# A change to a kernel

A Trainium2 kernel in raw Bass. Each change is traced through the code before it is run; then its result is given, and at the end why.

## The inputs

From the reference program:

~~~python
D_MODEL = 1024
BATCH = 1
SEQ = 256
DEPTH = 2
PLE_DIM = 256
HEAD_DIM = 128
MIX_WIDTH = D_MODEL
N_HEADS_A = MIX_WIDTH // (2 * HEAD_DIM)
A_QK_DIM = HEAD_DIM // 2
A_V_DIM = HEAD_DIM
N_HEADS_B = MIX_WIDTH // (2 * HEAD_DIM)
N_HEADS_C = MIX_WIDTH // HEAD_DIM
ROPE_THETA = 500000.0
ROPE_FRACTION = 4
QBLK = 128
DILATED_PATTERNS = ((128, 1), (512, 4), (2048, 16))
FORGET_BIAS_INIT = 2.0
RMS_EPS = 1e-6
N_EVEN = (DEPTH + 1) // 2
N_ODD = DEPTH // 2
A_QK_WIDTH = N_HEADS_A * 2 * A_QK_DIM
A_V_WIDTH = N_HEADS_A * A_V_DIM
B_WIDTH = N_HEADS_B * HEAD_DIM
EVEN_IN = 2 * A_QK_WIDTH + A_V_WIDTH + 3 * B_WIDTH + N_HEADS_B + MIX_WIDTH
ODD_IN = 4 * MIX_WIDTH
GRID_W = 64
CTX_LEN = 256
HEAD_DIM_2 = 64
A_HEADS = (D_MODEL // HEAD_DIM_2) // 2
A_KV_HEADS = 2
A_WIDTH = A_HEADS * HEAD_DIM_2
B_HEADS = (D_MODEL // HEAD_DIM_2) // 2
B_WIDTH_2 = B_HEADS * HEAD_DIM_2
DECAY_LORA = 64
ICLR_LORA = 64
GATE_LORA = 128
C_HEADS = D_MODEL // HEAD_DIM_2
C_KV_HEADS = 4
def setup_inputs(seed=0):
    out = dict(first_inputs(seed))
    for name, value in second_inputs(seed + 1).items():
        if name != "x":
            out[name + "_2"] = value
    return out
def setup_inputs(seed=0):
    import zlib
    import numpy as np
    out = dict(_drawn_inputs(seed))
    spreads = {}
    factors = {'norm_g': 4.308,
     'b_forget': 64.0,
     'qn_a': 8.0,
     'kn_a': 8.0,
     'qn_b': 8.0,
     'kn_b': 8.0,
     'lam_q1': 8.0,
     'lam_q2': 2.767,
     'subln_g': 8.0,
     'qn_c': 8.0,
     'kn_c': 8.0,
     'b_mod_2': 11.476,
     'q_gain_2': 64.0,
     'k_gain_2': 64.0,
     'rwkv_w2_2': 5.659,
     'rwkv_a0_2': 3.381,
     'rwkv_a2_2': 2.744,
     'rwkv_k_k_2': 64.0,
     'rwkv_k_a_2': 59.576,
     'rwkv_gn_w_2': 64.0,
     'rwkv_gn_b_2': 64.0,
     'sink_2': 177.449,
     'ctx_2': 5.187,
     'c_ctx_2': 5.608,
     'ffn_in_2': 4.73,
     'ffn_out_2': 4.756,
     'rwkv_r_k_2': 8.0,
     'odd_w_in_2': 8.0,
     'odd_w_out_2': 8.0}
    for name, (base, spread) in spreads.items():
        noise = np.random.default_rng([zlib.crc32(name.encode()), seed]).standard_normal(out[name].shape)
        drawn = base * np.exp(spread * noise) if base else spread * noise
        out[name] = __import__('jax').numpy.asarray(drawn.astype(out[name].dtype))
    for name, factor in factors.items():
        out[name] = (out[name] * factor).astype(out[name].dtype)
    return out
~~~

## The kernel

This version passes the check below. Parts that the changes do not touch are left out, as marked.

~~~python
from contextlib import ExitStack
import numpy as np
import concourse.bass as bass
from concourse import mybir
ALU = mybir.AluOpType
ACT = mybir.ActivationFunctionType
F32 = mybir.dt.float32
F32R = mybir.dt.float32r
I32 = mybir.dt.int32
AX_X = mybir.AxisListType.X
P = 128
D = 1024
KC = D // P
SEQ = 256
CTX = 256
TOK = SEQ + CTX
COLS = 256
TILE = KC * COLS
RING = 3
BANKS = 8
# ... lines 21 to 26 left out
WARM, WARM_PARTED = 9, 5
# ... lines 28 to 31 left out
D_FF = 2816
FFC = D_FF // P
C = 64
# ... lines 35 to 40 left out
LEVELS = 6
LATE_FROM, LATE_OVER, OUT_FROM = 1, 57, 95
FF_IN_PAIRS = FFC // 2
ADDED = 5
class Unit:
    def __init__(self, scores, parts, outs, dst, bufs, mask=None, mask_at=0, extra=0, minus=False):
        self.scores, self.parts, self.outs, self.dst, self.bufs = scores, parts, outs, dst, bufs
# ... lines 48 to 70 left out
    pair = np.zeros((P, P))
# ... lines 72 to 145 left out
    for layer in range(2):
# ... lines 147 to 177 left out
        self.slot, self.taken = 0, 0
# ... lines 179 to 184 left out
FF_OUT_PARTS = [(0, 8), (8, 8), (16, 6)]
# ... lines 186 to 191 left out
    halves = [("v", tile, m, j) for j, tile in enumerate(mixer["v"]) for m in range(2)]
# ... lines 193 to 260 left out
        self.flat, self.tok, self.gain, self.dim, self.scale, self.rope = flat, tok, gain, dim, scale, rope
# ... lines 262 to 273 left out
        for kind, tile, m, _ in mixer_halves(layer):
# ... lines 275 to 297 left out
    return kind in ("split", "mixed") and tok == TOK
# ... lines 299 to 301 left out
    return which in ((0, 6), (1, 0))
# ... lines 303 to 306 left out
        self.kind, self.tile, self.m, self.k0, self.nk, self.c = kind, tile, m, k0, nk, c
def ffn_halves(order, n):
    halves = []
    for at, (name, which, j) in enumerate(order):
# ... lines 311 to 318 left out
    halves = []
# ... lines 320 to 333 left out
    halves = [Half(kind, order.index((name, 0, tile)), m, 0, KC, c) for kind, tile, m, c in mixer_halves(layer)[DIRECT:]]
    for kind, at in (("out", order.index((out, 0, 0))), ("gate", order.index(("w_gate", layer, 0)))):
# ... lines 336 to 343 left out
    def next(self):
        self.n += 1
        return (self.n - 1) % BANKS, (self.n - 1) // BANKS
# ... lines 347 to 350 left out
        before = self.seen.get(name, 0)
        self.seen[name] = before + more
        return before
def build(nc, ins, out):
    order = weight_order()
    with ExitStack() as ctx:
        def sb(name, shape, dt=F32, stack=ctx):
            return stack.enter_context(nc.sbuf_tensor(name, shape, dt))
        sems = {}
        def sem(name):
            if name not in sems:
                sems[name] = ctx.enter_context(nc.semaphore(name))
            return sems[name]
        psum = [ctx.enter_context(nc.psum_tensor(f"bank{b}", [P, 512], F32)) for b in range(BANKS)]
        bank_full = [sem(f"bank_full{b}") for b in range(BANKS)]
        bank_free = [sem(f"bank_free{b}") for b in range(BANKS)]
# ... lines 367 to 378 left out
        modv = sb("modv", [P, 2, 9, KC, 2])
# ... lines 380 to 436 left out
        ph5 = phase("ffn", {n: ([P, k, TOK], F32R) for n, k in (("x_hi", KC), ("x_lo", KC), ("h_hi", FFC), ("h_lo", FFC))})
        chunks_of = phase("ffn_in", {"below": f(2 * KC + FFC, TOK), "scaled": f(KC, TOK)})
        ffn_gate, ffn_hidden = sq2, rs2
        squares_of = [sq2[:, 0, :], sq2[:, 1, :], rs2[:, 0, :], rs2[:, 1, :]]
        squares = [squares_of[0]] + [squares_of[1 + (c - 1) % 3] for c in range(1, KC)]
        halves_of = [ffn_halves(order, n) for n in range(4)]
# ... lines 443 to 453 left out
        def last_half(n):
            s = n % LAST_SPLITS
            return [ph5[name][:, 4 * s:4 * s + 4, SEQ:TOK].rearrange("p c (k m) -> p c k m", m=P) for name in ("h_hi", "h_lo")]
# ... lines 457 to 749 left out
        def _(pe):
# ... lines 751 to 758 left out
            def take_bank():
                b, use = turns.next()
                if use:
                    pe.wait_ge(bank_free[b], use)
                return psum[b], bank_full[b]
# ... lines 764 to 774 left out
            def release_tile(product=None):
                done_tiles[0] += 1
                last_product[0] = turns.n - 1 if product is None else product
            def first(mm):
                if done_tiles[0]:
                    mm.then_inc(sem("tile_used"), done_tiles[0])
                    done_tiles[0] = 0
# ... lines 782 to 798 left out
            def sum_squares(c, parts, counted=None):
                if c == 0:
                    sums[:] = [take_bank() for _ in parts]
                    sums_base[0] = tally("squares", counted or KC - 1 + len(parts))
                if c < ADDED:
                    return
                if c == ADDED:
                    pe.wait_ge(sem("square_added"), tally("square_added", ADDED) + ADDED)
                else:
                    pe.wait_ge(sem("squares"), sums_base[0] + c + 1)
                for t, cols in enumerate(parts):
                    bank, full = sums[t]
                    if c == KC - 1 and t:
                        pe.wait_ge(sem("squares"), sums_base[0] + KC + 1)
                    mm = pe.matmul(bank[:, 0:cols.stop - cols.start], ones, squares[0 if c == ADDED else c][:, cols],
                                   start=c == ADDED, stop=c == KC - 1)
                    if c == KC - 1:
                        mm.then_inc(full, 1)
            sums, sums_base = [], [0]
            def keep_busy(bank, times=WARM):
                for _ in range(times):
                    pe.matmul(bank[:, 0:3 * P], ident, base[:, 0:3 * P], start=True, stop=True)
# ... lines 821 to 830 left out
            def wait_normed(kc, later=0):
                pe.wait_ge(sem("normed"), tally.seen.get("normed", 0) - KC * (1 + later) + kc + 1)
# ... lines 833 to 840 left out
                    pe.wait_ge(sem("w_split"), b_w + c + 1)
# ... lines 842 to 858 left out
                            mm.then_inc(sem("w_used"), 1)
# ... lines 860 to 867 left out
                pe.wait_ge(sem("w_split"), out_base[0] + c + 1)
# ... lines 869 to 882 left out
                    mm.then_inc(sem("w_used"), 1)
# ... lines 884 to 899 left out
                def enter(c):
                    h = parts_out[c]
                    pe.wait_ge(sem("w_split"), out_base[0] + c + 1)
                    tile_no[0] = h.tile + 1
                    if h.m == 1:
                        release_tile()
                def products(c, t, kc, begins):
                    high, low = mixed_half(0)(c)
                    bank = to[c - KC + 2][t]
                    hi, lo = ph2["x_hi"][:, kc, halves[t]], ph2["x_lo"][:, kc, halves[t]]
                    mm = pe.matmul(bank, high[:, kc, :], hi, start=begins, stop=False, skip_group_check=True)
                    if t == 0 and kc == 0:
                        first(mm)
                    mm = pe.matmul(bank, high[:, kc, :], lo, start=False, stop=False, skip_group_check=True)
                    if kc == 0 and t == c - KC + 2:
                        mm.then_inc(sem("w_used"), 1)
                    return pe.matmul(bank, low[:, kc, :], hi, start=False, stop=kc == KC - 1, skip_group_check=True)
# ... lines 917 to 957 left out
                    pe.wait_ge(sem("w_split"), b_w + 1)
# ... lines 959 to 972 left out
                            mm.then_inc(sem("w_used"), 1)
# ... lines 974 to 990 left out
                                    pe.wait_ge(sem("w_split"), b_w + 2)
# ... lines 992 to 996 left out
                    pe.wait_ge(sem("w_split"), b_w + n + 1)
# ... lines 998 to 1011 left out
                            mm.then_inc(sem("w_used"), 1)
# ... lines 1013 to 1112 left out
            def attention_pairs(us):
# ... lines 1114 to 1116 left out
                def step(i):
                    if i < n:
                        two = us[2 * i:2 * i + 2]
                        taken = [take_bank() for _ in two]
                        at = 0
                        for k, (_, _, width, _) in enumerate(two[0].scores):
                            for u, (bank, full) in zip(two, taken):
                                lhs, rhs, _, _ = u.scores[k]
# ... lines 1125 to 1159 left out
                pe.wait_ge(sem("w_split"), first_base[0] + n + 1)
# ... lines 1161 to 1173 left out
                        mm.then_inc(sem("w_used"), 1)
                    mm = pe.matmul(bank[:, 0:SEQ], low[:, kc, :], x_hi[:, kc, :], start=False, stop=kc == KC - 1)
                mm.then_inc(full, 1)
            def mixer(layer):
# ... lines 1178 to 1180 left out
                taken = {}
# ... lines 1182 to 1210 left out
                for what, i in mixer_order(layer):
# ... lines 1212 to 1217 left out
                    elif what == "unit":
# ... lines 1219 to 1223 left out
                        if i == 3:
                            b, use = taken["v"]
                            pe.wait_ge(bank_free[b], use + 1)
                        scores(i)
            def leave(layer):
# ... lines 1229 to 1231 left out
                for c in range(KC):
                    bank, full = take_bank()
                    for kc in range(2):
                        mm = pe.matmul(bank[:, 0:SEQ], ple[:, kc, c * P:(c + 1) * P], pin[:, kc, :],
                                       start=kc == 0, stop=kc == 1)
                        if kc == 0:
                            first(mm)
                    mm.then_inc(full, 1)
                release_tile()
# ... lines 1241 to 1243 left out
                    pe.wait_ge(sem("sums_split"), KC * layer + kc + 1)
                at = len(halves_first[layer]) - 2 * KC
                for c in range(KC):
                    split_products(layer, at + c, *o_parts, c == 0 and wait_output)
                for c in range(KC):
                    split_products(layer, at + KC + c, ph1["x_hi"], ph1["x_lo"], c == 0 and wait_sum)
                    if c == 2:
# ... lines 1251 to 1257 stand in the diff
                def parts(n, kc):
                    return (t[:, kc // 2, kc % 2, :] if last_ffn else t[:, kc, :] for t in (last_half(n) if last_ffn else split_half(n)))
                next_parts = token_parts(tok, (layer, which) != (1, 1))
                begun = 2 if last_ffn else EARLY
                entry = deferred((layer, 6 * which))
                lags = LAGS_ENTRY if entry else (0, 0, 0) if last_ffn else LAGS_LATE
                taken = [take_bank() for _ in range(2)]
                def enter(n):
                    if n == 2:
                        taken.append(take_bank())
                    pe.wait_ge(sem("w_split"), b_w + n + 1)
                    tile_no[0] = halves[n].tile + 1
                    if n == 1:
                        release_tile()
                def chunk(n, t, cols, kc):
                    begins, ends = t == 0 and kc == 0, cols.stop == tok and kc == KC - 1
                    if begins:
                        enter(n)
                    bank, full = taken[n]
                    hi, lo = ph5["x_hi"][:, kc, cols], ph5["x_lo"][:, kc, cols]
                    w_high, w_low = parts(n, kc)
                    mm = pe.matmul(bank[:, cols], w_high, hi, start=begins, stop=False, skip_group_check=True)
                    if begins:
                        first(mm)
                    mm = pe.matmul(bank[:, cols], w_high, lo, start=False, stop=False, skip_group_check=True)
                    if n and ends:
                        mm.then_inc(sem("w_used"), 1)
# ... lines 1285 to 1300 left out
                ends = ends_by_tokens(layer, which)
                counted = KC + 2 if ends else None
                for n, h in enumerate(halves):
                    if n < begun or (ends and h.kind == "out" and h.c >= KC - 2):
                        continue
                    pe.wait_ge(sem("w_split"), b_w + n + 1)
# ... lines 1307 to 1318 left out
                    summing = h.kind == "out" and h.k0 + h.nk == FFC and h.m == 1 and h.c > 1
# ... lines 1320 to 1323 left out
                    for kc in range(h.nk):
# ... lines 1325 to 1327 left out
                        w_high, w_low = parts(n, kc)
                        if h.kind == "out":
                            hi, lo, last = ph5["h_hi"][:, k, 0:tok], ph5["h_lo"][:, k, 0:tok], k == FFC - 1
                            if h.c == 0:
                                pe.wait_ge(sem("hidden"), b_h + k + 1)
                        else:
                            hi, lo, last = ph5["x_hi"][:, kc, 0:tok], ph5["x_lo"][:, kc, 0:tok], kc == KC - 1
# ... lines 1335 to 1339 left out
                            mm.then_inc(sem("w_used"), 1)
# ... lines 1341 to 1348 left out
                    pe.wait_ge(sem("w_split"), b_w + n + 1)
# ... lines 1350 to 1352 left out
                def products(n, t, kc, used):
                    h = halves[n]
                    k, bank, cols = h.k0 + kc, to[h.m][t], next_parts[t]
                    w_high, w_low = parts(n, kc)
                    mm = pe.matmul(bank, w_high, ph5["h_hi"][:, k, cols], start=k == 0 and (t == 0 or h.m == 0), stop=False, skip_group_check=True)
                    if t == 0 and kc == 0:
                        first(mm)
                    mm = pe.matmul(bank, w_high, ph5["h_lo"][:, k, cols], start=False, stop=False, skip_group_check=True)
                    if used and kc == 0:
                        mm.then_inc(sem("w_used"), 1)
                    return pe.matmul(bank, w_low, ph5["h_hi"][:, k, cols], start=False, stop=k == FFC - 1, skip_group_check=True)
# ... lines 1364 to 1369 left out
                nk = halves[end - 1].nk
# ... lines 1371 to 1385 left out
            def recurrence():
# ... lines 1387 to 1413 left out
                def small(product, h, c):
                    bank, lhs, rhs, swapped, part = product
# ... lines 1416 to 1428 left out
                def step(what, i, *more):
# ... lines 1430 to 1470 left out
                    if what == "products":
                        k, nth = more
                        if k == 0:
                            near, pair, far = (take_bank() for _ in range(3))
                            for g in range(4):
                                for c in range(2):
                                    rows = [by_head(nth ^ d) for d in range(2)]
# ... lines 1478 to 1487 left out
                        taken = [take_bank() for d in range(2)]
# ... lines 1489 to 1605 left out
        def _(act):
# ... lines 1607 to 1609 left out
            def link(ins):
                chain[0] += 1
                ins.then_inc(sem("act_step"), 1)
                act.wait_ge(sem("act_step"), chain[0])
            def full_bank():
                b, use = turns.next()
                act.wait_ge(bank_full[b], use + 1)
                return psum[b], bank_free[b]
            def wait_read(free):
                act.wait_ge(free, (turns.n - 1) // BANKS + 1)
# ... lines 1620 to 1645 left out
                nc.scalar.activation(ph2["x_hi"][:, kc, 0:tok], ph2["o"][:, kc, 0:tok], ACT.Copy).then_inc(sem("o_hi_ready"), 1)
# ... lines 1647 to 1779 left out
            def take_sums(parts):
                sums[:] = [turns.next() for _ in parts]
# ... lines 1782 to 1834 left out
                    act.wait_ge(sem("w_used"), used + n - slots + 1)
# ... lines 1836 to 1840 left out
                    act.wait_ge(sem("w_used"), used + n - LAST_SPLITS + 1)
                nc.scalar.activation(last_half(n)[0][:, 0:h.nk // 2], raw_last(h), ACT.Copy).then_inc(sem("w_hi_ready"), 1)
            def norm_stage(kind, which, tok, summed):
# ... lines 1844 to 1865 left out
                if kind in ("split", "mixed"):
# ... lines 1867 to 1869 left out
                    x_hi = (ph5 if kind == "split" else mixed[layer])["x_hi"]
                    for n in range(KC * len(by_token)):
                        kc, part = n % KC, by_token[n // KC]
# ... lines 1873 to 1904 left out
            def attention(us):
# ... lines 1906 to 1908 left out
                def step(i):
# ... lines 1910 to 1928 left out
                    if i >= 3:
# ... lines 1930 to 1932 left out
                        p0, dv, _ = u.outs[0]
# ... lines 1934 to 1937 left out
            def attention_pairs(us):
# ... lines 1939 to 1941 left out
                def step(i):
                    taken = [turns.next() for _ in range(2)] if i < n else []
# ... lines 1944 to 1969 left out
            def mixer(layer):
# ... lines 1971 to 2008 left out
                def silu():
# ... lines 2010 to 2012 left out
                    for h in raw:
                        c = halves[h][3]
                        nc.scalar.activation(ph1["z"][:, c, :], ph1["z"][:, c, :], ACT.Silu).then_inc(sem("z_ready"), 1)
# ... lines 2016 to 2028 left out
            def leave(layer):
                b_u, b_x = tally("gate_used", KC), tally("x_embedded", KC)
                at = len(halves_first[layer]) - 2 * KC
                for g in range(KC // 2):
                    act.wait_ge(sem("gated"), KC // 2 * layer + g + 1)
                    nc.scalar.activation(o_parts[0][:, 2 * g:2 * g + 2, :], ph1["o"][:, 2 * g:2 * g + 2, :],
                                         ACT.Copy).then_inc(sem("outputs_hi"), 1)
                for c in range(KC):
                    bank, free = full_bank()
                    nc.scalar.activation(hn[:, c, 0:SEQ], bank[:, 0:SEQ], ACT.Copy).then_inc(free, 1)
                def sum_high(c):
                    b, use = came[c]
                    act.wait_ge(bank_free[b], use + 1)
                    nc.scalar.activation(ph1["x_hi"][:, c, :], x[:, c, 0:SEQ], ACT.Copy).then_inc(sem("sums_hi"), 1)
# ... lines 2043 to 2050 left out
                def embedded(c):
# ... lines 2052 to 2059 left out
                    if c == KC - 1:
                        added[0] += ADDED
                for c in range(KC):
                    if c == 3:
                        take_sums(token_parts(SEQ, layer))
                    if c + 2 < KC:
                        first_weight(layer, at + KC + c + 2)
                    bank, free = full_bank()
                    if c >= 2:
                        act.wait_ge(sem("gate_used"), b_u + c - 1)
                    nc.scalar.activation(ph1["gate"][:, c % 2, :], bank[:, 0:SEQ], ACT.Sigmoid).then_inc(free, 1)
                    if c == KC - 1:
                        exp_and_ln()
                    if c:
                        embedded(c - 1)
                embedded(KC - 1)
            def ffn(layer, which, tok):
# ... lines 2077 to 2082 stand in the diff
                pair_of = {}
                ends = ends_by_tokens(layer, which)
                next_parts = token_parts(tok, (layer, which) != (1, 1))
                for n, h in enumerate(halves):
                    if layer == 1 and which == 1:
                        for k in range(EARLY if n == 0 else n + AHEAD, min(n + AHEAD + 1, len(halves))):
                            split_high_last(halves, k, b_u)
                    elif n == 0:
                        split_high(halves, EARLY, b_u)
# ... lines 2092 to 2115 stand in the diff
                    if n and before.kind == "out" and before.k0 + before.nk == FFC and not (ends and before.c >= KC - 2):
                        updated(before)
                if (layer, which) in ((0, 0), (0, 1)):
                    act.wait_ge(sem("w_used"), b_u + len(halves) - 2)
                if (layer, which) == (0, 0):
                    split_high(parts_of[0], 0, 0, mixed_half(0), 0)
                if (layer, which) == (0, 1):
                    for n in range(EARLY):
                        split_high(halves_of[2 * layer + which + 1], n, 0)
                if ends:
# ... lines 2126 to 2133 left out
            def recurrence():
                def tokens_of_v(t):
                    bank, free = full_bank()
                    nc.scalar.activation(ph3["vt"][:, t, :], bank[:, :], ACT.Copy).then_inc(free, 1)
                    wait_read(free)
                    act.nop().then_inc(sem("vt_ready"), 1)
# ... lines 2140 to 2158 left out
                def step(d, what, i, *more):
                    halves, way = wkv_halves(d), scan[d]
                    if what == "tokens":
                        if i >= 2:
                            act.wait_ge(sem(f"state_ready{d}"), 1 + 2 * (i - 1))
                        for dst in (way["ktok"][i % 2], way["btok"][i % 2]):
                            bank, free = full_bank()
                            nc.scalar.activation(dst, bank[:, :], ACT.Copy).then_inc(free, 1)
                            wait_read(free)
                        act.nop().then_inc(sem(f"tok_ready{d}"), 1)
                    elif what == "products" and more[0] == 0:
# ... lines 2170 to 2174 left out
                        if d == 0:
                            nc.scalar.activation(way["nt"][:, cols], bank[:, 0:256], ACT.Copy).then_inc(sem("nt_ready0"), 1)
                        else:
                            pair = bank[:, :].rearrange("p (n t) -> p n t", n=2)
                            nc.scalar.activation(ph3["temps"][:, 0:2, cols], pair, ACT.Copy).then_inc(free, 1)
# ... lines 2180 to 2246 left out
        def _(dve):
# ... lines 2248 to 2250 left out
            def link(ins):
                chain[0] += 1
                ins.then_inc(sem("dve_step"), 1)
                dve.wait_ge(sem("dve_step"), chain[0])
            def full_bank():
                b, use = turns.next()
                dve.wait_ge(bank_full[b], use + 1)
                return psum[b], bank_free[b]
            def wait_read(free):
                dve.wait_ge(free, (turns.n - 1) // BANKS + 1)
# ... lines 2261 to 2305 left out
            def take_sums(parts):
                sums[:] = [turns.next() for _ in parts]
# ... lines 2308 to 2345 left out
                                ALU.subtract).then_inc(sem("w_split"), 1)
# ... lines 2347 to 2353 left out
                                ALU.subtract).then_inc(sem("w_split"), 1)
# ... lines 2355 to 2378 left out
                    V.tensor_tensor(to["x_lo"][:, kc, cols], scaled[:, kc, cols], to["x_hi"][:, kc, cols].bitcast(F32),
                                    ALU.subtract).then_inc(sem("normed"), 1)
# ... lines 2381 to 2425 left out
                V.tensor_tensor(ph2["x_lo"][:, kc, 0:tok], ph2["o"][:, kc, 0:tok], ph2["x_hi"][:, kc, 0:tok].bitcast(F32),
                                ALU.subtract).then_inc(sem("o_split"), 1)
# ... lines 2428 to 2484 left out
            def bonus_in(hf):
                cols = half_cols[hf]
                for m in range(4):
                    last = V.scalar_tensor_tensor(bonus_of[hf][:, m, :], ph3["r"][:, m, cols], param("r_k", m), ph3["k"][:, m, cols],
# ... lines 2489 to 2551 left out
            def gated_add(bank, free, layer, v, c, parts):
                for k in range(parts[-1].stop // SEQ):
                    cols = slice(k * SEQ, (k + 1) * SEQ)
                    last = V.scalar_tensor_tensor(x[:, c, cols], bank[:, cols], modv[:, layer, v, c, k:k + 1],
# ... lines 2556 to 2585 left out
            def attention(us):
# ... lines 2587 to 2589 left out
                def largest(i):
                    if i < n:
# ... lines 2592 to 2594 left out
                        if u.mask is not None:
                            part = src[:, :, u.mask_at:u.mask_at + u.mask.shape[2]]
# ... lines 2597 to 2623 left out
            def attention_pairs(us):
                n = len(us) // 2
                lag, read, slots = PAIR_LAG, {}, 2 * PAIR_LAG + 2
                def largest(i):
                    read[i] = []
                    for e in range(2):
                        u = us[2 * i + e]
                        bank, _ = full_bank()
                        read[i].append(((turns.n - 1) % BANKS, (turns.n - 1) // BANKS))
                        src = bank[:, 0:u.width].rearrange("p (k w) -> p k w", k=u.parts)
                        if u.mask is not None:
                            part = src[:, :, u.mask_at:u.mask_at + u.mask.shape[2]]
# ... lines 2636 to 2666 left out
            def mixer(layer):
# ... lines 2668 to 2677 left out
                def products(h):
                    kind, _, m, _ = halves[h]
                    if kind != "heads":
                        if m == 0:
                            beside[0] = side.take()
                        if beside[0] is not None:
                            modulate(beside[0], [2 * m, 2 * m + 1], ph1["products"])
                def rope_tables():
                    magic = 1.5 * 2 ** 23
                    two_pi = 2 * np.pi
                    hi = float(np.float32(6.28125))
                    mid = float(np.float32(np.round((two_pi - hi) * 2 ** 20) / 2 ** 20))
                    lo = float(two_pi - hi - mid)
# ... lines 2691 to 2731 left out
                for g in range(KC // 2):
                    if 25 + 2 * g <= SILU_AFTER[layer]:
                        dve.wait_ge(sem("z_ready"), b_z + 2 * g + 2)
                    else:
# ... lines 2736 to 2738 left out
                        dve.wait_ge(bank_free[b], use + 1)
                    b, use = came_out[last_unit[g]]
                    dve.wait_ge(bank_free[b], use + 1)
                    o, z = (ph1[name][:, 2 * g:2 * g + 2, :] for name in ("o", "z"))
                    V.tensor_tensor(o, o, z, ALU.mult).then_inc(sem("gated"), 1)
            def leave(layer):
                b_u, b_x = tally("gate_used", KC), tally("x_embedded", KC)
                beside = [None]
                def products(c):
                    if c % 2 == 0:
                        beside[0] = side.take()
                    if beside[0] is not None:
                        modulate(beside[0], [2 * (c % 2), 2 * (c % 2) + 1], ph1["products"])
# ... lines 2752 to 2758 left out
                    V.tensor_tensor(ph1["x_lo"][:, c, :], x[:, c, 0:SEQ], ph1["x_hi"][:, c, :].bitcast(F32),
                                    ALU.subtract).then_inc(sem("sums_split"), 1)
                held = [turns.next() for c in range(KC)]
                for c in range(KC):
                    split_low(halves_first[layer], at + c + 2, first_half)
                    bank, free = full_bank()
                    V.tensor_tensor(x[:, c, 0:SEQ], bank[:, 0:SEQ], x[:, c, 0:SEQ], ALU.add).then_inc(free, 1)
                    if c:
                        sum_low(c - 1)
                    products(c)
                sum_low(KC - 1)
                for c in range(KC):
                    if c == 3:
                        take_sums(token_parts(SEQ, layer))
# ... lines 2773 to 2776 left out
                    for b, use in (held[c], turns.next()):
                        dve.wait_ge(bank_free[b], use + 1)
                    V.tensor_tensor(hn[:, c, 0:SEQ], hn[:, c, 0:SEQ], ph1["gate"][:, c % 2, :], ALU.mult).then_inc(sem("gate_used"), 1)
                    dve.wait_ge(sem("gate_used"), b_u + c + 1)
                    V.tensor_tensor(hn[:, c, 0:SEQ], hn[:, c, 0:SEQ], x[:, c, 0:SEQ], ALU.add).then_inc(sem("x_embedded"), 1)
                    products(c)
                dve.wait_ge(sem("x_embedded"), b_x + KC)
                for c in range(0, KC, 4):
                    link(V.tensor_copy(x[:, c:c + 4, 0:SEQ], hn[:, c:c + 4, 0:SEQ]))
            def ffn(layer, which, tok):
                halves = halves_of[2 * layer + which]
# ... lines 2788 to 2793 stand in the diff
                                    ph5["h_hi"][:, c, 0:tok].bitcast(F32), ALU.subtract).then_inc(sem("hidden"), 1)
                for n, h in enumerate(halves):
                    if layer == 1 and which == 1:
                        for k in range(EARLY if n == 0 else n + AHEAD, min(n + AHEAD + 1, len(halves))):
                            split_low_last(halves, k)
                    elif n == 0:
                        split_low(halves, EARLY)
# ... lines 2801 to 2803 left out
                    if h.kind == "out" and h.k0 == 0 and 1 <= h.c - 2 <= ADDED:
                        add_square(h.c - 2, tok, KC + 2 if ends else KC - 1 + len(next_parts))
                    before = halves[n - 1] if n else h
                    if n and before.kind == "up":
                        hidden_low(before.c)
                    if h.kind != "up" and h.m == 0:
# ... lines 2810 to 2817 stand in the diff
                        V.tensor_tensor(ffn_hidden[:, h.c % 2, 0:tok], bank[:, 0:tok], ffn_gate[:, h.c % 2, 0:tok],
                                        ALU.mult).then_inc(sem("product_ready"), 1)
                        dve.wait_ge(sem("product_ready"), b_p + h.c + 1)
# ... lines 2821 to 2833 stand in the diff
                            dve.wait_ge(bank_full[b], use + 1)
                            gated_add(psum[b], bank_free[b], layer, 2 if which == 0 else 8, h.c, next_parts)
                if ends:
                    last_gate["at"] = layer, 2 if which == 0 else 8
                    if (layer, which) == (0, 1):
                        split_low(halves_of[2], 0)
                    first_updates([2] if (layer, which) == (0, 1) else [])
            def recurrence():
                def two(t):
                    return t.rearrange("p (k t) -> p k t", k=2)
                def bonus(hf):
                    for g in range(2):
                        v = ph3["v"][:, 2 * g:2 * g + 2, half_cols[hf]]
                        bank, free = full_bank()
                        V.tensor_tensor(v, two(bank[:, :]), v, ALU.mult).then_inc(free, 1)
                def read(what, hf, g):
                    pick = (slice(None), slice(2 * g, 2 * g + 2), half_cols[hf])
                    y = y_sum[pick]
                    if what == "centre":
                        if g == 0:
                            dve.nop().then_inc(sem("y_ready"), 1)
                        bank, free = full_bank()
                        V.scalar_tensor_tensor(y, two(bank[:, :]), -1.0 / 64, y, ALU.mult, ALU.add).then_inc(free, 1)
                        wait_read(free)
                        dve.nop().then_inc(sem("centred"), 1)
                    elif what == "square":
                        mean(root_v[g], TOK, 1.0 / 64, GN_EPS)
                    elif what == "normed":
                        refine(root_r[g], root_v[g])
                        link(V.tensor_tensor(y, y, two(root_r[g]), ALU.mult))
                        dve.nop().then_inc(sem("y_scaled"), 1)
# ... lines 2865 to 2869 left out
                for d in range(2):
                    link(V.memset(scan[d]["state"][:, 0], 0.0))
                    dve.nop().then_inc(sem(f"state_ready{d}"), 1)
# ... lines 2873 to 2875 left out
                def update(i, kind, d, lvl):
                    inverse = kind == "inverse"
                    parity = d if inverse else 1 - d
                    part = blocks(scan[d]["m"] if inverse else scan[d]["mt"][i % 2], lvl, parity)
                    bank, free = full_bank()
                    link(V.tensor_tensor(part, part, blocks(bank[:, :], lvl, parity), ALU.subtract))
                    dve.nop().then_inc(free, 1)
                    dve.nop().then_inc(sem(f"m_ready{d}" if inverse else f"mt_ready{d}"), 1)
                def step(d, what, i, *more):
# ... lines 2885 to 2889 left out
                    elif what == "products":
# ... lines 2891 to 2907 left out
                        else:
                            parts = (((way["kkt"], LEVELS + 1), (way["rkt"], LEVELS + 2)), ((way["rbt"], LEVELS + 2),))[k - 1]
                            for n, (dst, mask) in enumerate(parts):
                                last = V.tensor_tensor(four(dst[i % 2][:, cols]), four(bank[:, 256 * n:256 * n + 256]),
# ... lines 2912 to 2980 left out
def _tile(w, k0, nk, j):
    out = np.zeros((P, KC, COLS), np.float32)
    part = w[k0 * P:(k0 + nk) * P, j * COLS:(j + 1) * COLS]
# ... lines 2984 to 2989 left out
def _lay_out(i):
# ... lines 2991 to 3005 left out
    for n, (name, a, j) in enumerate(order):
# ... lines 3007 to 3012 left out
        elif name == "ffn_out":
            k0, nk = FF_OUT_PARTS[j[0]]
# ... lines 3015 to 3064 left out
~~~

## The check

Each version is built for the chip and then run in the instruction-level simulator with its race detector on. The run must end, and the outputs must be finite and agree with the reference within bounds. A version can fail by a data race, a semaphore race, a deadlock, NaN or inf, wrong values, a read of memory that it has not written, or a refusal by the build. The simulator fills memory that was never written with NaN and refuses most reads of bytes that still belong to an earlier tile.

## Change 1, to the kernel above

~~~diff
--- before.py
+++ after.py
@@ -1251,7 +1251,64 @@
                         sum_squares(0, token_parts(SEQ, layer))
                 for c in range(ADDED, KC):
                     sum_squares(c, token_parts(SEQ, layer))
+            def ffn_by_rows(tok):
+                halves = halves_of[3]
+                b_h, b_w = tally("hidden", FFC), tally("w_split", len(halves))
+                parts = [slice(0, tok)]
+                def two_banks():
+                    return [take_bank() for _ in range(2)]
+                def enter(n):
+                    pe.wait_ge(sem("w_split"), b_w + n + 1)
+                    tile_no[0] = halves[n].tile + 1
+                    if halves[n].m == 1:
+                        release_tile()
+                def products(n, kc, to, hi, lo, begins, ends):
+                    w_high, w_low = (t[:, kc // 2, kc % 2, :] for t in last_half(n))
+                    for k, (w, part) in enumerate(((w_high, hi), (w_high, lo), (w_low, hi))):
+                        for g, (bank, full) in enumerate(to):
+                            rows = slice(g * C, (g + 1) * C)
+                            mm = pe.matmul(bank[:, 0:tok], w[rows, :], part[rows, :], start=begins and k == 0, stop=ends and k == 2)
+                            if kc == 0 and k == 0 and g == 0:
+                                first(mm)
+                            if kc == 0 and k == 1 and g == 1 and n > 0:
+                                mm.then_inc(sem("w_used"), 1)
+                            if ends and k == 2:
+                                mm.then_inc(full, 1)
+                taken = [two_banks() for _ in range(2)]
+                keep_busy(taken[0][0][0], WARM)
+                for kc in range(KC):
+                    wait_normed(kc)
+                    for n in range(2):
+                        if kc == 0:
+                            enter(n)
+                        products(n, kc, taken[n], ph5["x_hi"][:, kc, 0:tok], ph5["x_lo"][:, kc, 0:tok], kc == 0, kc == KC - 1)
+                for n, h in enumerate(halves):
+                    if n < 2:
+                        continue
+                    enter(n)
+                    if h.kind != "out":
+                        to = two_banks()
+                        for kc in range(KC):
+                            products(n, kc, to, ph5["x_hi"][:, kc, 0:tok], ph5["x_lo"][:, kc, 0:tok], kc == 0, kc == KC - 1)
+                        continue
+                    if h.k0 == 0 and h.m == 0:
+                        pair = [two_banks(), two_banks()]
+                        if h.c == KC - 2:
+                            sum_squares(0, parts)
+                    summing = h.k0 + h.nk == FFC and h.m == 1
+                    if summing and h.c == KC - 1:
+                        sum_squares(ADDED, parts)
+                    for kc in range(h.nk):
+                        k = h.k0 + kc
+                        if summing and h.c == KC - 1 and kc == h.nk - 2:
+                            sum_squares(KC - 2, parts)
+                        if h.c == 0:
+                            pe.wait_ge(sem("hidden"), b_h + k + 1)
+                        products(n, kc, pair[h.m], ph5["h_hi"][:, k, 0:tok], ph5["h_lo"][:, k, 0:tok], k == 0, k == FFC - 1)
+                sum_squares(KC - 1, parts)
             def ffn(layer, which, tok):
+                if (layer, which) == (1, 1):
+                    return ffn_by_rows(tok)
                 halves = halves_of[2 * layer + which]
                 b_h, b_w = tally("hidden", FFC), tally("w_split", len(halves))
                 last_ffn = layer == 1 and which == 1
@@ -2077,6 +2134,13 @@
                 halves = halves_of[2 * layer + which]
                 b_g, b_p, b_u = tally("gate_ready", FFC), tally("product_ready", FFC), tally("w_used", len(halves) - 1)
                 other_table()
+                by_rows = (layer, which) == (1, 1)
+                def upper_rows(to, tok):
+                    bank, free = full_bank()
+                    nc.scalar.activation(to, bank[:, 0:tok], ACT.Copy).then_inc(free, 1)
+                    wait_read(free)
+                    act.nop().then_inc(sem("rows_copied"), 1)
+                    turns.next()
                 act.wait_ge(sem("normed"), tally.seen["normed"])
                 def updated(h):
                     square(h.c, next_parts, pair_of[h.c // 2][h.m])
@@ -2092,24 +2156,37 @@
                         split_high(halves, EARLY + 1, b_u)
                     elif EARLY + 1 < n + 1 < len(halves):
                         split_high(halves, n + 1, b_u)
-                    if h.kind == "gate":
+                    if h.kind == "gate" and by_rows:
+                        upper_rows(ffn_gate[:, h.c % 2, SEQ:TOK], tok)
+                        act.wait_ge(sem("gate_summed"), h.c + 1)
+                        nc.scalar.activation(ffn_gate[:, h.c % 2, 0:tok], ffn_gate[:, h.c % 2, SEQ:TOK],
+                                             ACT.Silu).then_inc(sem("gate_ready"), 1)
+                    elif h.kind == "gate":
                         bank, free = full_bank()
                         nc.scalar.activation(ffn_gate[:, h.c % 2, 0:tok], bank[:, 0:tok], ACT.Silu).then_inc(sem("gate_ready"), 1)
                         act.wait_ge(sem("gate_ready"), b_g + h.c + 1)
                         act.nop().then_inc(free, 1)
                     elif h.kind == "up":
-                        turns.next()
+                        if by_rows:
+                            upper_rows(ffn_hidden[:, h.c % 2, SEQ:TOK], tok)
+                        else:
+                            turns.next()
                         act.wait_ge(sem("product_ready"), b_p + h.c + 1)
                         nc.scalar.activation(ph5["h_hi"][:, h.c, 0:tok], ffn_hidden[:, h.c % 2, 0:tok],
                                              ACT.Copy).then_inc(sem("hidden_hi"), 1)
                     else:
                         if h.k0 == 0 and h.m == 0:
-                            if h.c == 4:
+                            if h.c == 4 and not by_rows:
                                 take_sums(next_parts)
                             if h.c == KC - 2:
                                 exp_and_ln()
                             if h.c == KC - 2 and ends:
                                 last_came[KC - 2], last_came["later"], last_came[KC - 1] = turns.next(), turns.next(), turns.next()
+                            elif by_rows:
+                                four = [turns.next() for _ in range(4)]
+                                pair_of[h.c // 2] = [four[1], four[3]]
+                                if h.c == KC - 2:
+                                    take_sums(next_parts)
                             else:
                                 pair_of[h.c // 2] = [turns.next(), turns.next()]
                     before = halves[n - 1]
@@ -2788,6 +2865,13 @@
                 next_parts = token_parts(tok, (layer, which) != (1, 1))
                 ends = ends_by_tokens(layer, which)
                 b_g, b_p, b_h = tally("gate_ready", FFC), tally("product_ready", FFC), tally("hidden_hi", FFC)
+                by_rows = (layer, which) == (1, 1)
+                def lower_rows(to, n, tok):
+                    turns.next()
+                    bank, free = full_bank()
+                    dve.wait_ge(sem("rows_copied"), n + 1)
+                    link(V.tensor_tensor(to, to, bank[:, 0:tok], ALU.add))
+                    dve.nop().then_inc(free, 1)
                 def hidden_low(c):
                     dve.wait_ge(sem("hidden_hi"), b_h + c + 1)
                     V.tensor_tensor(ph5["h_lo"][:, c, 0:tok], ffn_hidden[:, c % 2, 0:tok],
@@ -2810,8 +2894,16 @@
                         t = side.take()
                     if t is not None:
                         modulate(t, [2 * h.m, 2 * h.m + 1] if h.kind == "out" else [2 * (h.kind == "up") + h.m])
-                    if h.kind == "gate":
+                    if h.kind == "gate" and by_rows:
+                        lower_rows(ffn_gate[:, h.c % 2, SEQ:TOK], n, tok)
+                        dve.nop().then_inc(sem("gate_summed"), 1)
+                    elif h.kind == "gate":
                         turns.next()
+                    elif h.kind == "up" and by_rows:
+                        lower_rows(ffn_hidden[:, h.c % 2, SEQ:TOK], n, tok)
+                        dve.wait_ge(sem("gate_ready"), b_g + h.c + 1)
+                        V.tensor_tensor(ffn_hidden[:, h.c % 2, 0:tok], ffn_hidden[:, h.c % 2, SEQ:TOK], ffn_gate[:, h.c % 2, 0:tok],
+                                        ALU.mult).then_inc(sem("product_ready"), 1)
                     elif h.kind == "up":
                         bank, free = full_bank()
                         dve.wait_ge(sem("gate_ready"), b_g + h.c + 1)
@@ -2821,13 +2913,25 @@
                         dve.nop().then_inc(free, 1)
                     else:
                         if h.k0 == 0 and h.m == 0:
-                            if h.c == 4:
+                            if h.c == 4 and not by_rows:
                                 take_sums(next_parts)
                             if h.c == KC - 2 and ends:
                                 last_came[KC - 2], last_came["later"], last_came[KC - 1] = turns.next(), turns.next(), turns.next()
+                            elif by_rows:
+                                four = [turns.next() for _ in range(4)]
+                                pair = [four[0:2], four[2:4]]
+                                if h.c == KC - 2:
+                                    take_sums(next_parts)
                             else:
                                 pair = [turns.next(), turns.next()]
-                        if h.k0 + h.nk == FFC and not (ends and h.c >= KC - 2):
+                        if h.k0 + h.nk == FFC and by_rows:
+                            cols = slice(0, tok)
+                            for b, use in pair[h.m]:
+                                dve.wait_ge(bank_full[b], use + 1)
+                                link(V.scalar_tensor_tensor(x[:, h.c, cols], psum[b][:, cols], modv[:, layer, 8, h.c, 0:1],
+                                                            x[:, h.c, cols], ALU.mult, ALU.add))
+                                dve.nop().then_inc(bank_free[b], 1)
+                        elif h.k0 + h.nk == FFC and not (ends and h.c >= KC - 2):
                             b, use = pair[h.m]
                             if h.c == KC - 1 and (layer, which) == (0, 0):
                                 split_low(parts_of[0], 0, mixed_half(0))
~~~

### Trace

1. The diff, hunk by hunk.
- PE: new `ffn_by_rows(tok)` for (1, 1). It makes two 64-row products per weight into two banks, with new placements of `w_used` and `sum_squares`.
- PE: `ffn` returns through it.
- ACT: `upper_rows` copies a bank to SBUF and increments `rows_copied`.
- ACT: gate and up use columns `SEQ:TOK` of `ffn_gate` (sq2) and `ffn_hidden` (rs2). Out takes `four` turns, and `take_sums` moves from c=4 to c=6.
- DVE: `lower_rows` adds the second bank.
- DVE: gate increments `gate_summed`, and up multiplies out of `SEQ:TOK`.
- DVE: out takes four turns, updates `x` twice per chunk and moves `take_sums`.

2. Do the three engines count banks alike? PE takes two per gate or up half. ACT does `full_bank()` and later `turns.next()`. DVE does `turns.next()` and then `full_bank()`. Each moves by two, ACT reading the first bank and DVE the second. For out at c = 0, 2, 4, 6, PE takes `[two_banks(), two_banks()]`; ACT and DVE take four turns. At c = 6 PE takes one more in `sum_squares(0, parts)` after the pair; ACT and DVE call `take_sums(next_parts)` after `four`. The counts agree if `token_parts(tok, False)` has one part. Its body is left out, and so is that of `ends_by_tokens`, whose false branch (1, 1) has to take. The printed lines do not contradict either.

3. Is every bank freed exactly once per use? The first gate/up bank is freed by the ACT copy. The second is freed by `dve.nop().then_inc(free, 1)` after `link`, so the read has completed. Each out bank is freed once, inside `for b, use in pair[h.m]`. A sequencer nop alone would not show completion, but `link` waits on the engine instruction's own increment. `wait_read(free)` does the same for `rows_copied`: it runs before the second `turns.next()`, so its turn number is still the copied bank's.

4. Semaphore values. `rows_copied` rises once per gate/up half in order: 1 after half 0, 3 after half 2, 88 after the last of 88 halves. DVE waits `n + 1`, and all gate/up halves stand before the out halves. `gate_summed` rises once per gate, and ACT waits `h.c + 1`. `gate_ready`, `product_ready` and `hidden_hi` still rise FFC times each.

5. Buffer reuse in `SEQ:TOK`. Gate c=0: ACT writes slot 0, DVE adds after `rows_copied`, ACT reads it after `gate_summed`. At c=2 ACT writes slot 0 again. Before that it passed up 0, where `product_ready` followed DVE's `gate_ready` wait, so the Silu read is complete. That wait also orders DVE's read of `ffn_gate[0, 0:tok]` before the next Silu write. For `ffn_hidden`, the upper copy at c+2 follows ACT's `product_ready` wait for c, which covers the multiply's read. DVE's write of `0:tok` at c+2 follows `hidden_low(c)` with linked instructions between, and that call waited for `hidden_hi`. At entry ACT waits for all of `normed`, so the norm's use of sq2 and rs2 is over.

6. Is the product legal? `w[rows, :]` and `part[rows, :]` start at partition 0 or 64, the same for both operands. The Trainium skill (PSUM page) warns that different row tiles must not write one bank at once. Row group 0 always writes the first bank of `to` and group 1 the second, so they never meet in one bank. Each bank gets its own `start` at `begins and k == 0` and `stop` at `ends and k == 2`. `keep_busy` writes `taken[0][0][0]` before that start, over all rows, and is its own closed group. DVE's add has one PSUM input and one SBUF input; the ACT copy writes SBUF.

7. `w_used`: does it still mean that half n-1 is finished? For n ≥ 2 the increment is on the second product's g=1 at kc=0, after all of half n-1. For n=1 the loop is interleaved: at kc=0 half 1 increments while half 0 still has kc = 1..7 to read. The replaced line used `if n and ends`, at the last kc. So the value 1 arrives too early. Who acts on it? The split of half `LAST_SPLITS` into slot 0 waits `used + n - LAST_SPLITS + 1`, which is used + 1. Nothing else reuses slot 0 sooner.

8. When is that split issued? ACT issues split k at iteration k - `AHEAD`. The tops of the loops run `range(EARLY if n == 0 else n + AHEAD, ...)`. If `AHEAD` is below `LAST_SPLITS`, the split comes at iteration 1 or later. By then ACT has waited for half 0's first `bank_full` and for `gate_summed`, which DVE gives only after the second bank is full. Both increments sit on half 0's last products. DVE's low split at iteration 1 likewise follows `lower_rows` for half 0. MATMULs complete in program order by the tensor engine page, so slot 0 has been read. Only `AHEAD >= LAST_SPLITS` would expose it. Both constants are left out; a split at iteration 0 that waits for a used slot before reading the first bank would be an odd choice. The total of `w_used` stays `len(halves) - 1`, and the value 2 already implies half 0.

9. Is x complete for the first products? `wait_normed(kc)` waits for `seen - KC + kc + 1`. If the norm runs by token parts (`n // KC` selects the part), this is the last part's chunk, so the earlier part's columns are done too. The full width is covered.

10. Out stage at c = 7. `pair_of` holds `four[1]` and `four[3]`, the second bank of each chunk. DVE frees it only after both linked adds, so ACT squares a finished `x`. `sum_squares(ADDED)` in the last half waits for `square_added`. DVE's `add_square(5)` comes at c=7, k0=0, four halves earlier. `sum_squares(6)` waits for base+7, given after DVE's update at half L-1, whose bank is already full. `sum_squares(7)` comes after the last stop. Its start/stop run is 5, 6, 7 as before.

11. Could the sum bank deadlock? At c=6 it reuses the bank of `four[0]` at c=4, freed at half n6-2. DVE there needs the split of n6-2+`AHEAD`, hence `w_used` of n6-1+`AHEAD`-`LAST_SPLITS`, while PE has given n6-1. This does not block. ACT waiting on DVE for `gate_summed` is also safe, as its high split is issued at the top of the same iteration.

12. `tile_used` and `hidden`: `enter` releases a tile at m=1, and `first(mm)` reports it at kc=0 of that half. PE waits for `hidden` in all halves with c=0, and c=1 halves of the same k0 follow them. `k0 == 0` starts and `k == 21` ends each group.

13. Weighing. The one real weakening is the early `w_used` at n=1, possible only under unseen constants; with `AHEAD` below `LAST_SPLITS` the `bank_full` waits of half 0 close it. If it opened, it would be a data race on slot 0. Next come the unseen `token_parts` and `ends_by_tokens`. The riskiest new access is ACT's split over slot 0, closed by `act.wait_ge(sem("gate_summed"), h.c + 1)`. The forecast is a pass.

Verdict before the run: it passes the check (chance of passing: 75 in 100).

### Result

The version passed the check. It also gave the right result on a Trainium2 chip.

## Why change 1 passed

A near version deadlocked:

~~~text
DeadlockException: Deadlock detected!
simulate(): machine quiescent with 42 timeline(s) still parked — deadlock:
  core 0 I-18821: parked on SemWait { wait: SyncWait { sync_type: semaphore, id: 114, ant_name: Some("bank_free6"), wait_mode: sem_ge_imm, wait_value: Some(122), wait_reg: None }, receive_overhead_ns: 29 }
  core 0 I-1
~~~

From that version to this one (the hunks that bear on the fault; 5 others are left out):

~~~diff
--- before.py
+++ after.py
@@ -1294,7 +1294,7 @@
                     if h.k0 == 0 and h.m == 0:
                         pair = [two_banks(), two_banks()]
+                        if h.c == KC - 2:
+                            sum_squares(0, parts)
                     summing = h.k0 + h.nk == FFC and h.m == 1
-                    if summing and h.c == 3:
-                        sum_squares(0, parts)
                     if summing and h.c == KC - 1:
                         sum_squares(ADDED, parts)
@@ -2171,5 +2177,5 @@
                     else:
                         if h.k0 == 0 and h.m == 0:
-                            if h.c == 4:
+                            if h.c == 4 and not by_rows:
                                 take_sums(next_parts)
                             if h.c == KC - 2:
@@ -2180,4 +2186,6 @@
                                 four = [turns.next() for _ in range(4)]
                                 pair_of[h.c // 2] = [four[1], four[3]]
+                                if h.c == KC - 2:
+                                    take_sums(next_parts)
                             else:
                                 pair_of[h.c // 2] = [turns.next(), turns.next()]
@@ -2910,5 +2914,5 @@
                     else:
                         if h.k0 == 0 and h.m == 0:
-                            if h.c == 4:
+                            if h.c == 4 and not by_rows:
                                 take_sums(next_parts)
                             if h.c == KC - 2 and ends:
@@ -2917,4 +2921,6 @@
                                 four = [turns.next() for _ in range(4)]
                                 pair = [four[0:2], four[2:4]]
+                                if h.c == KC - 2:
+                                    take_sums(next_parts)
                             else:
                                 pair = [turns.next(), turns.next()]
~~~

The fragile place is the bank that holds the squares' sum. It stays taken from `sum_squares(0, parts)` until it is freed, which can only follow the stop at `sum_squares(KC - 1, parts)`, after all output halves. Each output pair now takes four banks out of `BANKS = 8`.

In the near version PE took the sum bank at `if summing and h.c == 3:`. Call that turn T. The c=4 pair then takes T+1 to T+4, and the c=6 pair T+5 to T+8. Turn T+8 is the sum bank again. `take_bank` waits for a `bank_free` that can only follow the sums' stop, which PE issues later. The message shows a wait on `bank_free6` for 122; it names neither engine nor partner, so that this is PE's fourth take at c=6 is likely.

Here `if h.c == KC - 2: sum_squares(0, parts)` stands after `pair = [two_banks(), two_banks()]`. The pairs are T to T+3 and T+4 to T+7, and the sum is T+8. That reuses c=4's first bank, which DVE frees through `dve.nop().then_inc(bank_free[b], 1)`, and this FFN takes no bank after it. ACT and DVE move `take_sums(next_parts)` to the same turn. The rule comes from the code: eight banks, taken in rotation.

The trace in hindsight. The forecast was right. Step 11 decided it, with step 2's matching turns: the sum bank reuses `four[0]` of c=4, which is already on its way to being freed. It never says that the old place makes a ninth turn meet a held bank, and step 13 ranks slot 0 as the riskiest place instead.

Step 4 is false: "88 after the last of 88 halves". `FFC` is 22, with one gate and one up half per chunk, so there are 44 and `rows_copied` ends at 44. The `n + 1` waits still match.

Steps 2, 8, 9 and 11 rested on left-out `token_parts`, `ends_by_tokens`, `AHEAD`, `LAST_SPLITS` or norm lines. The pass settles the turn counts and shows no race on slot 0 in the simulator; the chip gave the right result.

To carry over. When a change makes each output take more PSUM banks from a rotation, count the turns from every bank held across later takes to its release. With eight banks, the eighth take after it waits for the held bank itself.
